# A change to a kernel

A Trainium2 kernel in raw Bass. Each change is traced through the code before it is run; then its result is given, and at the end why.

## The inputs

From the reference program:

~~~python
D_MODEL = 1024
BATCH = 1
SEQ = 512
DEPTH = 1
DEC_BATCH = 8
DEC_SEQ = 8
PAST_LEN = 4096
PAGE_SIZE = 128
BRANCH_W = 512
CHUNK = 128
GM_GROUPS = 8
GM_HD = BRANCH_W // GM_GROUPS
RW_HEADS = 8
RW_HD = BRANCH_W // RW_HEADS
RW_W_LORA = 64
RW_A_LORA = 64
RW_G_LORA = 128
RW_COLS = 3 * BRANCH_W + RW_W_LORA + RW_A_LORA + RW_G_LORA
XA_HEADS = 4
XA_HD = BRANCH_W // XA_HEADS
N_MEM = 256
N_BRANCH = 3
IN_COLS = 2 * BRANCH_W + RW_COLS + BRANCH_W + N_BRANCH * D_MODEL
IN_SPLITS = (BRANCH_W, 2 * BRANCH_W, 2 * BRANCH_W + RW_COLS, 3 * BRANCH_W + RW_COLS)
RW_SPLITS = (BRANCH_W, 2 * BRANCH_W, 3 * BRANCH_W, 3 * BRANCH_W + RW_W_LORA,
             3 * BRANCH_W + RW_W_LORA + RW_A_LORA)
N_GROUPS = 4
EXP_PER_GROUP = 8
EXP_TOPK = 2
EXP_FF = 512
RMS_EPS = 1e-6
LN_EPS = 1e-5
GN_EPS = 64e-5
kernel_name = "hybrid_gmlp_rwkv7_memxattn_hiermoe_step"
~~~

The reference program's inputs, by name, type and shape:

~~~text
x_prompt: float32 [1, 512, 1024]
x_sample: float32 [8, 8, 1024]
state_rwkv_S: float32 [1, 8, 8, 64, 64]
state_rwkv_shift: float32 [1, 8, 1792]
cache_mem_k: float32 [1, 8, 256, 4, 128]
cache_mem_v: float32 [1, 8, 256, 4, 128]
mem_prompt: float32 [1, 256, 1024]
norm1_g: float32 [1, 1024]
w_in: float32 [1, 1024, 6400]
gate_b: float32 [1, 3072]
gm_ln_g: float32 [1, 512]
gm_ln_b: float32 [1, 512]
gm_ws: float32 [1, 8, 128, 128]
gm_bs: float32 [1, 8, 128]
rw_mu: float32 [1, 1792]
rw_w0: float32 [1, 512]
rw_w2: float32 [1, 64, 512]
rw_a0: float32 [1, 512]
rw_a2: float32 [1, 64, 512]
rw_g2: float32 [1, 128, 512]
rw_k_k: float32 [1, 512]
rw_k_a: float32 [1, 512]
rw_r_k: float32 [1, 8, 64]
rw_lnx_g: float32 [1, 512]
rw_lnx_b: float32 [1, 512]
xa_wk: float32 [1, 1024, 512]
xa_wv: float32 [1, 1024, 512]
w_branch: float32 [1, 3, 512, 1024]
w_out: float32 [1, 1024, 1024]
norm2_g: float32 [1, 1024]
rg_w: float32 [1, 1024, 4]
rg_b: float32 [1, 4]
re_w: float32 [1, 4, 1024, 8]
re_b: float32 [1, 4, 8]
e_wg: float32 [1, 4, 8, 1024, 512]
e_wu: float32 [1, 4, 8, 1024, 512]
e_wd: float32 [1, 4, 8, 512, 1024]
final_g: float32 [1024]
~~~

## The kernel

This version passes the check below. Parts that the changes do not touch are left out, as marked.

~~~python
from contextlib import ExitStack
import concourse.bass as bass
import concourse.mybir as mybir
import numpy as np
from concourse.alu_op_type import AluOpType as ALU
ACT = mybir.ActivationFunctionType
AX = mybir.AxisListType
F32 = mybir.dt.float32
F32R = mybir.dt.float32r
I32 = mybir.dt.int32
U32 = mybir.dt.uint32
D = 1024
KD = D // 128
SEQ = 512
DB, DS = 8, 8
NS = DB * DS
NT = SEQ + NS
W = 512
NB = W // 128
TILES = [(128 * t, 128) for t in range(SEQ // 128)] + [(SEQ, NS)]
C = 64
NC = SEQ // C
RW = 3 * W + 256
RB = RW // 128
HD = 64
CH = 128
GG = 8
NM = 256
XH = 4
# ... lines 30 to 50 left out
    def done(self, instruction, name):
        assert self.names[self.next % len(self.names)] == name, (self.names[self.next % len(self.names)], name)
        self.next += 1
        instruction.then_inc(self.sem, 1)
    def wait(self, engine, name, i=0):
        value = i * len(self.names) + (self.ahead * len(self.names) + self.at[name])
        if isinstance(i, int):
            engine.wait_ge(self.sem, value)
        else:
            await_round(engine, self.sem, value)
# ... lines 61 to 64 left out
        self.engine, self.sem, self.base, self.n = engine, sem, 0, 0
# ... lines 66 to 76 left out
def unit_plan():
    chunks, units = [], []
    def add(kind, src, width, parts, tiles=KD):
        chunks.append((kind, src, width, tiles))
        step = width // parts
        for p in range(parts):
            n = sum(u[0] == kind for u in units)
            units.append((kind, n, len(chunks) - 1, p * step, (p + 1) * step, tiles))
# ... lines 85 to 92 left out
    for dp in range(D // 256):
        for b in range(3):
            add("merge", ("merge", (b, dp)), 256, 2, KD + NB)
    for c in range(D // W):
        add("out", ("out", c * W), W, 2)
    return chunks, units
def build(nc, x_prompt, x_sample, state_rwkv_S, state_rwkv_shift, cache_mem_k, cache_mem_v, mem_prompt,
# ... lines 100 to 104 left out
    ctx = ExitStack()
    with ctx:
# ... lines 107 to 109 left out
            cursor[0] += (nbytes + 63) // 64 * 64
            assert cursor[0] <= 229368, cursor[0]
            return at
        def sb(name, shape, dtype=F32, at=None):
            n = 4
            for s in shape[1:]:
                n *= s
# ... lines 117 to 123 stand in the diff
        before = sb("before", [128, 128])
        same_head = sb("same_head", [128, 128])
        low_s = sb("low_s", [128, 2, 64])
        up_s = sb("up_s", [128, 2, 64])
        up_i = sb("up_i", [128, 2, 64])
        own = sb("own", [128, DB])
        restart = sb("restart", [128, NT])
        par = sb("par", [128, P_END])
        bs_t = sb("bs_t", [128, GG])
        bs_s = sb("bs_s", [NS, GG])
        ssq = sb("ssq", [128, 8])
        rstd = sb("rstd", [128, 8])
        xnh_at = place(4 * KD * NT)
        xnl_at = place(4 * KD * NT)
        xnh = sb("xnh", [128, KD, NT], F32R, xnh_at)
        xnl = sb("xnl", [128, KD, NT], F32R, xnl_at)
# ... lines 140 to 151 left out
        rows = sb("rows", [P_GB + 24, 128], F32, z3 + 28672)
        okr = sb("bsn", [GG, 128], F32, z3 + 29184)
        pt = sb("pt", [128, RB, 585], F32, z + 18432)
# ... lines 155 to 209 left out
        wsn = sb("wsn", [NS, GG, NS], F32, z3 + 28672)
        wst = sb("wst", [NS, GG, NS], F32, z3 + 30720)
# ... lines 212 to 215 left out
        qt = sb("qt", [128, XH, NT], F32, z3)
        mn = sb("mn", [128, 2, D], F32, z3 + 9216)
        qm = sb("qm", [128, XH, NT], F32, z3 + 9216)
        mth = sb("mth", [128, KD, NM], F32R, z3 + 18432)
        mtl = sb("mtl", [128, KD, NM], F32R, z3 + 26624)
# ... lines 221 to 228 left out
        oh = sb("oh", [128, 3 * NB, NT], F32R, z3)
        ol = sb("ol", [128, 3 * NB, NT], F32R, z3 + 27648)
        mt = sb("mt", [128, KD, NT], F32, z)
        gate = [sb(f"gate{n}", [128, NT], F32, z + 18432 + 2304 * n) for n in range(2)]
        prod = sb("prod", [128, NT], F32, z + 18432 + 4608)
        assert z3 + 55296 <= 229368
        mh = sb("mh", [128, KD, NT], F32R, xnh_at)
        ml = sb("ml", [128, KD, NT], F32R, xnl_at)
# ... lines 237 to 241 left out
        xt2 = sb("xt2", [128, KD, NT], F32, z)
        g2b = sb("g2b", [128, D], F32, z + 18432)
        wr = sb("wr", [128, KD, NG + EX], F32, z + 22528)
# ... lines 245 to 279 left out
        xs = [sb("xs0", [128, KD, 2 * CAP], F32R, xnh_at + 32768), sb("xs1", [128, KD, 2 * CAP], F32R, z3 + 36864)]
# ... lines 281 to 299 left out
        xs32 = sb("xs32", [128, KD, CAP], F32, z3 + 36864)
# ... lines 301 to 306 left out
        chunks, units = unit_plan()
        RWKV_UNITS = 7
        kinds = [u[0] for u in units]
        first_unit = {k: kinds.index(k) for k in kinds}
# ... lines 311 to 319 left out
        hi_ready, lo_ready, unit_used = sem("hi_ready"), sem("lo_ready"), sem("unit_used")
        blocks_done = sem("blocks_done")
        state_ready = sem("state_ready")
        act_evac = Steps(sem("act_evac"), [u for u, k in enumerate(kinds) if k != "wv" and k != "out"])
        dve_evac = Steps(sem("dve_evac"), [u for u, k in enumerate(kinds) if k not in ("u", "v", "wk")])
# ... lines 325 to 331 left out
        act_r = Steps(sem("act_r"), [("row", n) for n in range(4)] + [("pt", b) for b in range(RB)] + ["tanh", "ad", "gd"]
                      + [(w, b) for b in range(NB) for w in ("z", "a")] + [("sq", b) for b in range(NB)] + ["root"]
                      + [(w, b) for b in range(NB) for w in ("e1", "e2", "e3")])
        dve_r = Steps(sem("dve_r"), ["prev"] + [("mixed", b) for b in range(RB)]
# ... lines 336 to 366 left out
        act_m = Steps(sem("act_m"), [("oh", n) for n in range(3)] + ["mh0", "mh1"])
        dve_m = Steps(sem("dve_m"), [("ol", n) for n in range(3)] + ["ml0", "ml1"])
# ... lines 369 to 392 left out
        def moe_sp(sp):
# ... lines 394 to 408 left out
            sp.wait_ge(hi_ready, len(units))
            sp.wait_ge(lo_ready, len(units))
            first(0, 0, 0)
            first(0, 1, 1)
            sp.wait_ge(unit_used, len(units))
# ... lines 414 to 444 left out
            sp.dma_start(y_sample.rearrange("b t d -> (b t) d"), h[0:NS, 4, :]).then_inc(stored, 16)
            sp.wait_ge(stored, 16 * (6 + NB + 5))
        def moe_pe(pe):
            dve_evac.wait(pe, len(units) - 1)
# ... lines 449 to 460 left out
            for t, (t0, tn) in enumerate(TILES):
                for k in range(KD):
                    mm = pe.matmul(psum[4][0:tn, 36 * t:36 * t + 36], xt2[:, k, t0:t0 + tn], wr[:, k, :],
                                   start=(k == 0), stop=(k == KD - 1))
# ... lines 465 to 475 left out
            with pe.Fori(0, ROUNDS) as i:
                for s in range(2):
                    await_round(pe, gathered[s], 16 * i + 16)
                    for k in range(KD):
# ... lines 480 to 483 left out
                    for q in range(4):
                        dve_e.wait(pe, ("lo", s, q), i)
                        for k in range(KD):
                            for part in (wh, wl):
                                mm = pe.matmul(psum[q // 2][:, 256 * (q % 2):256 * (q % 2) + 256], xs[s][:, k, :],
                                               part[:, q % 3, 256 * k:256 * k + 256],
                                               start=(k == 0 and part is wh), stop=(k == KD - 1 and part is wl))
# ... lines 491 to 504 left out
                    for q in (4, 5):
                        dve_e.wait(pe, ("lo", s, q), i)
                        for c in range(2):
                            for k in range(2):
                                for part in (wh, wl):
                                    mm = pe.matmul(psum[4 + c][:, :], hs[:, 2 * (q - 4) + k, :],
                                                   part[:, q % 3, 1024 * k + 512 * c:1024 * k + 512 * c + 512],
                                                   start=(q == 4 and k == 0 and part is wh), stop=(q == 5 and k == 1 and part is wl))
# ... lines 513 to 578 left out
        def e_part(part, q):
            return part[:, q % 3, :].rearrange("p (k n) -> p k n", n=256)
        def moe_dve(dve, seq):
            dve_evac.wait(dve, len(units) - 1)
# ... lines 583 to 605 left out
            seq(dve.tensor_tensor(lg[0:NS, 4, :], psum[4][0:NS, 4 * n36:5 * n36], rb[0:NS, :], ALU.add))
            dve_t.done(dve.tensor_copy(lg8[:, :, 0:NG], lg[:, :, 0:NG]), "lg")
            dve_t.wait(dve, "lg")
            def top(src, n):
                for t in range(5):
                    last = dve.max(mx[n][:, t, :], src[:, t, :])
                seq(last)
                for t in range(5):
                    last = dve.max_index(mi[n][:, t, :], mx[n][:, t, :], src[:, t, :])
                seq(last)
# ... lines 616 to 644 left out
            dve_t.done(dve.tensor_tensor(sel[0:NS, 4, :], oh12[0:NS, 0, 4, :], oh12[0:NS, 1, 4, :], ALU.add), "sel")
# ... lines 646 to 741 left out
                    pool_e.done(pool.tensor_copy(is_[:, s:s + 1], tab[:, :, :].rearrange("p j e -> p (j e)")[:, bass.ds(2 * i + s, 1)]), ("is", s))
# ... lines 743 to 765 left out
        def general_pe(pe):
            with pe.If(some_overflow(pe)):
                with pe.Fori(0, EX) as e:
                    with pe.Fori(0, MORE) as j:
                        r = MORE * e + j
                        await_round(pe, more_gathered, 16 * r + 16)
                        for k in range(KD):
# ... lines 773 to 776 left out
                        for n in range(2):
                            for k in range(KD):
                                mm = pe.matmul(psum[n][0:CAP, :], xs32[:, k, :], slots[n][:, FF * k:FF * k + FF],
                                               start=(k == 0), stop=(k == KD - 1))
# ... lines 781 to 829 left out
        block = ctx.enter_context(nc.Block())
        @block.sync
        def _(sp):
            def chunk(j):
                kind, (what, where), width, _ = chunks[j]
                if j >= 2:
                    last = max(n for n, u in enumerate(units) if u[2] == j - 2)
                    sp.wait_ge(hi_ready, last + 1)
                    sp.wait_ge(lo_ready, last + 1)
                slot = ring[:, j % 2, :]
                if what == "merge":
                    b, dp = where
                    c = COL_G + b * D + dp * 256
                    sp.dma_start(slot[:, 0:KD * 256].rearrange("p (k n) -> p k n", n=256),
                                 w_in_v[:, :, c:c + 256]).then_inc(slot_loaded[j % 2], 16)
                    sp.dma_start(slot[:, KD * 256:(KD + NB) * 256].rearrange("p (k n) -> p k n", n=256),
# ... lines 846 to 849 left out
                sp.dma_start(slot[:, 0:KD * width].rearrange("p (k n) -> p k n", n=width),
# ... lines 851 to 856 left out
            sp.dma_start(x_sb[0:NS, 4, :], x_sample.rearrange("b t d -> (b t) d")).then_inc(x_loaded, 16)
            sp.dma_start(g1b[:, :], norm1_g.to_broadcast([128, D])).then_inc(g1_loaded, 16)
            for at, src in ((P_MU, rw_mu), (P_W0, rw_w0), (P_A0, rw_a0), (P_KK, rw_k_k), (P_KA, rw_k_a),
                            (P_RK, rw_r_k.rearrange("a h n -> a (h n)")), (P_GB, gate_b)):
                v = src.rearrange("a (c p) -> (a c) p", p=128)
                sp.dma_start(rows[at:at + v.shape[0], :], v).then_inc(par_loaded, 16)
# ... lines 863 to 865 left out
            for b in range(DB):
                sp.dma_start(bs_s[DS * b:DS * b + DS, :], gm_bs[0, :, 0:DS].rearrange("g t -> t g"),
# ... lines 868 to 901 left out
            for b in range(DB):
                sp.dma_start(wsn[DS * b:DS * b + DS, :, DS * b:DS * b + DS],
                             gm_ws[0, :, 0:DS, 0:DS].rearrange("g t s -> t g s")).then_inc(diag_loaded, 16)
# ... lines 905 to 907 left out
            store(gmlp_v_out[0].rearrange("b t w -> (b t) w"), vg[0:NS, 4, :])
# ... lines 909 to 913 left out
            act_evac.wait(sp, first_unit["wk"] + 1)
            store(mem_k_out[0, 0].rearrange("(m p) h d -> p m (h d)", p=128), kn[:, :, :])
            chunk(9)
            dve_evac.wait(sp, first_unit["wv"] + 1)
            store(mem_v_out[0, 0].rearrange("(m p) h d -> p m (h d)", p=128), vn[:, :, :])
            for n in range(2 * DB):
                src = (cache_mem_k if n < DB else cache_mem_v)[0, n % DB].rearrange("(m p) h d -> p m (h d)", p=128)
                if n == 0:
                    sp.wait_ge(unit_used, first_unit["wv"] + 2)
# ... lines 923 to 930 left out
            sp.wait_ge(unit_used, first_unit["out"])
            for t in range(4):
                sp.dma_start(h[:, t, :], x_prompt[0, 128 * t:128 * t + 128, :]).then_inc(x2_loaded, 16)
            sp.dma_start(h[0:NS, 4, :], x_sample.rearrange("b t d -> (b t) d")).then_inc(x2_loaded, 16)
            moe_sp(sp)
        @block.tensor
# ... lines 937 to 951 stand in the diff
                                pe.matmul(part, w_h, xh_(k, cols), start=(k == 0), stop=False)
                                pe.matmul(part, w_h, xl_(k, cols), start=False, stop=False)
                                mm = pe.matmul(part, w_l, xh_(k, cols), start=False, stop=(k == nk - 1))
                        return mm
                    def xn_(t):
# ... lines 957 to 969 stand in the diff
                        out = banks[t // 2][0:tn, 256 * (t % 2):256 * (t % 2) + 256]
                        for k in range(KD):
                            w_h, w_l = whi[:, 256 * k:256 * k + 256], wlo[:, 256 * k:256 * k + 256]
                            pe.matmul(out, hi_[:, k, t0:t0 + tn], w_h, start=(k == 0), stop=False)
                            pe.matmul(out, lo_[:, k, t0:t0 + tn], w_h, start=False, stop=False)
                            mm = pe.matmul(out, hi_[:, k, t0:t0 + tn], w_l, start=False, stop=(k == KD - 1))
                else:
                    for m in range(2):
                        out = banks[0][:, 256 * m:256 * m + 256]
                        for k in range(KD):
# ... lines 980 to 982 left out
                            mm = pe.matmul(out, mth[:, k, 128 * m:128 * m + 128], w_l, start=False, stop=(k == KD - 1))
# ... lines 984 to 991 left out
            pe.transpose(psum[7][:, 0:npar], rows[0:npar, :], ident[0:npar, 0:npar])
# ... lines 993 to 999 left out
                    mm = pe.transpose(psum[n % 7][:, 128 * k:128 * k + tn],
                                      x_sb[0:tn, t, 512 * g + 128 * k:512 * g + 128 * k + 128], ident[0:tn, 0:tn])
                pe_n1.done(mm, ("turned", t, g))
            dve_n1.wait(pe, ("lo", 4, 1))
            act_n1.wait(pe, "bs")
            pe.wait_ge(rw_loaded, 16 * 8)
# ... lines 1006 to 1011 stand in the diff
            for n in range(4):
                for b in range(4 * n, min(4 * n + 4, RB)):
                    mm = pe.transpose(psum[n][0:9, 128 * (b % 4):128 * (b % 4) + 128], pt[:, b, 512:585:9], ident[:, :])
                pe_r.done(mm, f"shift_out{n}")
            act_r.wait(pe, "ad")
            act_r.wait(pe, ("row", 3))
            for b in range(NB):
                if b >= 2:
                    act_r.wait(pe, ("a", b - 2))
                for w, p in (("z", 0), ("a", 64)):
                    n = 4 + 2 * (b % 2) + p // 64
                    pe.matmul(psum[n][:, :], w2[p:p + 64, 128 * b:128 * b + 128], wa[p:p + 64, 0:SEQ], start=True, stop=True)
                    mm = pe.matmul(psum[n - 4][:, 0:NS], w2[p:p + 64, 128 * b:128 * b + 128], wa[p:p + 64, SEQ:NT],
# ... lines 1025 to 1027 left out
            for b in range(NB):
                act_r.wait(pe, ("sq", b))
                if b >= 2:
                    dve_r.wait(pe, ("cut", b - 2))
                n = 4 + 2 * (b % 2)
                pe.matmul(psum[n][:, :], same_head[:, :], o_gm[:, b, 0:SEQ], start=True, stop=True)
                mm = pe.matmul(psum[n + 1][:, 0:NS], same_head[:, :], o_gm[:, b, SEQ:NT], start=True, stop=True)
                pe_r.done(mm, ("heads", b))
            for b in range(NB):
                dve_r.wait(pe, ("rk", b))
# ... lines 1038 to 1042 left out
            dve_r.wait(pe, "bonus")
            def each_head():
                for b in range(NB):
                    for p in (0, 64):
                        yield b, slice(p, p + 64)
            def scores(pe_t, act_t, i, sample):
# ... lines 1049 to 1061 left out
                for src, bank, col in ((vc, 3, 0), (bc, 3, 256), (kc, 4, 0)):
                    for b, q in each_head():
                        pe.matmul(psum[bank][q, col + 64 * b:col + 64 * b + 64], src[q, b, :], i64[q, :], start=True, stop=True)
# ... lines 1065 to 1069 left out
                for n in levels:
# ... lines 1071 to 1073 left out
                    last = n == levels[-1]
                    for b, q in each_head():
                        if not last:
# ... lines 1077 to 1079 left out
                        elif last:
# ... lines 1081 to 1168 left out
            act_evac.wait(pe, first_unit["v"] + 1)
# ... lines 1170 to 1174 left out
            for g in range(GG):
                mm = pe.transpose(psum[2][0:NS, NS * g:NS * g + NS], wsn[:, g, :], ident[0:NS, 0:NS])
# ... lines 1177 to 1185 left out
            for t, (t0, tn) in enumerate(TILES):
                dve_g.wait(pe, ("o", t))
                if t >= 3:
                    act_g.wait(pe, ("o", t - 3))
                for b in range(NB):
                    mm = pe.transpose(psum[t % 3][:, 128 * b:128 * b + tn], ug[0:tn, t, 128 * b:128 * b + 128],
                                      ident[0:tn, 0:tn])
# ... lines 1193 to 1198 stand in the diff
                if n >= 2:
                    dve_x.wait(pe, ("lo", *MG[n - 2]))
                for k in range(4):
                    mm = pe.transpose(bank[:, 128 * k:128 * k + 128], mn[:, m, 512 * g + 128 * k:512 * g + 128 * k + 128],
                                      ident[:, :])
                pe_x.done(mm, ("mem", m, g))
            dve_x.wait(pe, ("lo", 1, 1))
            units_of("wk", "wv")
            act_evac.wait(pe, first_unit["wk"] + 1)
            dve_evac.wait(pe, first_unit["wv"] + 1)
# ... lines 1209 to 1213 left out
            def score(t, t0, tn):
                for x in range(XH):
                    mm = pe.matmul(psum[x // 2][0:tn, NM * (x % 2):NM * (x % 2) + NM], qt[:, x, t0:t0 + tn], ktm[:, x, :],
# ... lines 1217 to 1237 left out
            for b in range(DB):
# ... lines 1239 to 1249 left out
                for x in range(XH):
                    mm = pe.matmul(psum[x // 2][0:NS, NM * (x % 2):NM * (x % 2) + NM], qm[:, x, NS * b:NS * b + NS],
# ... lines 1252 to 1254 left out
            for n in range(8):
                mm = pe.transpose(psum[2][:, NS * n:NS * n + NS], prob[0:NS, n // 2, 128 * (n % 2):128 * (n % 2) + 128],
                                  ident[0:NS, 0:NS])
            pe_x.done(mm, "sturned")
            act_x.wait(pe, "sturned")
            for b in range(DB):
                pe.wait_ge(kv_loaded[b % 4], 16 * (b // 4 + 3))
                for x in range(XH):
                    for m in range(2):
                        mm = pe.matmul(psum[4][:, NS * x + DS * b:NS * x + DS * b + DS], kvs[:, b % 4, m, 128 * x:128 * x + 128],
                                       prt[:, 2 * x + m, DS * b:DS * b + DS], start=(m == 0), stop=(m == 1))
                pe_v.done(mm, ("v", b))
            act_x.wait(pe, "so")
            dve_m.wait(pe, ("ol", 2))
# ... lines 1269 to 1279 left out
        def unit_raw(u):
            _, _, j, c0, c1, tiles = units[u]
            width = chunks[j][2]
            return ring[:, j % 2, 0:tiles * width].rearrange("p (k n) -> p k n", n=width)[:, :, c0:c1]
        def unit_part(part, u):
            _, _, _, c0, c1, tiles = units[u]
# ... lines 1286 to 1291 stand in the diff
        def _(act):
            seq = Sequence(act, act_seq)
            upto = split_plan()
            def split(u):
                j = units[u][2]
                act.wait_ge(slot_loaded[j % 2], chunk_count(j))
# ... lines 1298 to 1312 left out
            for n, (t, g) in enumerate(TG):
                t0, tn = TILES[t]
                pe_n1.wait(act, ("turned", t, g))
                act_n1.done(act.activation(xnh[:, 4 * g:4 * g + 4, t0:t0 + tn],
                                           psum[n % 7][:, :].rearrange("p (k n) -> p k n", n=128)[:, :, 0:tn],
                                           ACT.Copy), ("hi", t, g))
# ... lines 1319 to 1325 stand in the diff
                act_r.done(act.activation(sho[:, 512 * n:512 * n + w_], psum[n][0:9, 0:w_], ACT.Copy), ("row", n))
            for b in range(RB):
                dve_r.wait(act, ("mixed", b))
                act_r.done(act.activation(pt[:, b, 0:NT], mix[b % 2][:, :], ACT.Copy), ("pt", b))
            act_r.wait(act, ("pt", RB - 1))
            act_r.done(act.activation(wa[0:64, :], pt[0:64, 12, 0:NT], ACT.Tanh), "tanh")
            act_r.done(act.activation(wa[64:128, :], pt[64:128, 12, 0:NT], ACT.Copy), "ad")
            act_r.done(act.activation(pt[:, 13, 0:NT], pt[:, 13, 0:NT], ACT.Sigmoid), "gd")
            for b in range(NB):
                for w, p, dst, c in (("z", 0, sig, P_W0), ("a", 64, aa, P_A0)):
# ... lines 1336 to 1339 left out
                    act.activation(dst[:, b, 0:SEQ], psum[n][:, :], ACT.Sigmoid, bias=par[:, c + b:c + b + 1])
                    act_r.done(act.activation(dst[:, b, SEQ:NT], psum[n - 4][:, 0:NS], ACT.Sigmoid,
                                              bias=par[:, c + b:c + b + 1]), (w, b))
            for b in range(NB):
                dve_r.wait(act, ("kk", b))
                act_r.done(act.activation(o_gm[:, b, :], o_rw[:, b, :], ACT.Square), ("sq", b))
            dve_r.wait(act, ("cut", NB - 1))
            act_r.done(act.activation(o_gm[:, :, :], o_gm[:, :, :], ACT.Sqrt), "root")
            for b in range(NB):
                dve_r.wait(act, ("sum", b))
                if b >= 1:
                    dve_r.wait(act, ("done", b - 1))
                act_r.done(act.activation(e1[:, :], tmp1[:, :], ACT.Exp, scale=-DECAY), ("e1", b))
                dve_r.wait(act, ("less", b))
                act_r.done(act.activation(tmp2[:, :], tmp2[:, :], ACT.Exp, scale=-DECAY), ("e2", b))
                act_r.done(act.activation(tmp1[:, :], tmp1[:, :], ACT.Exp, scale=DECAY), ("e3", b))
            dve_r.wait(act, "bonus")
            dve_r.wait(act, ("done", NB - 1))
            def block_start(i, act_t, cols, rcols, sg):
                act.activation(ar[:, :, 0, :], o_rw[:, :, cols], ACT.Copy)
                act_t.done(act.activation(ar[:, :, 1, :], rcols, ACT.Copy), "ar")
                act.activation(bc[:, :, :], o_gm[:, :, cols], ACT.Copy)
# ... lines 1362 to 1371 left out
            with act.Fori(0, NC) as i:
                await_round(act, blocks_done, i + 1)
                block_start(i, act_b, bass.ds(i * C, C), pt[:, 0:NB, bass.ds(i * C, C)], pt[:, 13, bass.ds(i * C, C)])
# ... lines 1375 to 1392 left out
            block_start(0, act_s, slice(SEQ, NT), pt[:, 0:NB, SEQ:NT], pt[:, 13, SEQ:NT])
# ... lines 1394 to 1404 left out
            act_s.done(act.activation(o_rw[:, :, SEQ:NT], heads3(psum[7][:, 256:512]), ACT.Copy), "out")
            for u in range(first_unit["u"], first_unit["v"] + 2):
                upto(u + 3, split)
                act.wait_ge(unit_used, u + 1)
                if u == first_unit["u"]:
                    act.wait_ge(stored, 16 * (3 + NB))
# ... lines 1411 to 1419 stand in the diff
                act_g.done(act.activation(wt[:, 4 * n:4 * n + 4, :], psum[n][:, :].rearrange("p (g n) -> p g n", n=128),
                                          ACT.Copy), f"w{n}")
            pe_g.wait(act, "ws")
            act_g.done(act.activation(wst[:, :, :], psum[2][0:NS, :].rearrange("p (g n) -> p g n", n=NS), ACT.Copy), "ws")
            dve_g.wait(act, "var")
            act_g.done(act.activation(mv[:, :, 1], mv[:, :, 1], ACT.Sqrt), "root")
            for t, (t0, tn) in enumerate(TILES):
                pe_g.wait(act, ("turned", t))
                act_g.done(act.activation(o_gm[:, :, t0:t0 + tn],
                                          psum[t % 3][:, :].rearrange("p (b n) -> p b n", n=128)[:, :, 0:tn], ACT.Copy), ("o", t))
            for u in range(first_unit["q"], first_unit["q"] + 2):
# ... lines 1431 to 1437 stand in the diff
                                          psum[6 + n % 2][:, :].rearrange("p (k n) -> p k n", n=128), ACT.Copy), ("hi", m, g))
            for u in range(first_unit["wk"], first_unit["wv"] + 2):
                upto(min(u + 3, len(units)), split)
# ... lines 1441 to 1447 stand in the diff
                                          psum[6 + m][:, :].rearrange("p (x n) -> p x n", n=128), ACT.Copy), f"kt{m}")
            def exps(name, tn):
                dve_x.wait(act, ("max", name) if name is not None else "smax")
                for x in range(XH):
                    e = act.activation(prob[0:tn, x, :], psum[x // 2][0:tn, NM * (x % 2):NM * (x % 2) + NM], ACT.Exp,
                                       bias=smx[0:tn, 1, x:x + 1], scale=128 ** -0.5, accum_out=smx[0:tn, 2, x:x + 1])
# ... lines 1454 to 1466 left out
            exps(None, NS)
            pe_x.wait(act, "sturned")
            act_x.done(act.activation(prt[:, :, 0:NS], psum[2][:, :].rearrange("p (n t) -> p n t", t=NS), ACT.Copy), "sturned")
            pe_v.wait(act, ("v", DB - 1))
            act_x.done(act.activation(o_xa[:, :, SEQ:NT], psum[4][:, 0:XH * NS].rearrange("p (x t) -> p x t", t=NS),
                                      ACT.Copy), "so")
            act_x.wait(act, "so")
            for n, o in enumerate((o_gm, o_rw, o_xa)):
                act_m.done(act.activation(oh[:, NB * n:NB * n + NB, :], o[:, :, :], ACT.Copy), ("oh", n))
            for u in range(first_unit["merge"], first_unit["out"]):
                upto(min(u + 3, len(units)), split)
                act.wait_ge(unit_used, u + 1)
                n = units[u][1]
                b, d = (n // 2) % 3, 2 * (n // 6) + n % 2
# ... lines 1481 to 1488 stand in the diff
                act_m.done(act.activation(mh[:, 4 * n:4 * n + 4, :], mt[:, 4 * n:4 * n + 4, :], ACT.Copy), f"mh{n}")
            for u in range(first_unit["out"], len(units)):
                upto(min(u + 3, len(units)), split)
            moe_act(act, seq)
        @block.vector
        def _(dve):
# ... lines 1495 to 1509 left out
                                                     ALU.mult, ALU.mult), ("xn", t))
            act_n1.wait(dve, "par")
            dve_n1.done(dve.tensor_scalar(par[:, P_OK:P_END], par[:, P_KA:P_KA + 4], -1.0, 1.0, ALU.mult, ALU.add), "ok")
            for n, (t, g) in enumerate(TG):
                t0, tn = TILES[t]
                act_n1.wait(dve, ("hi", t, g))
# ... lines 1516 to 1522 stand in the diff
            for b in range(RB):
                last = dve.tensor_copy(samples(b)[:, :, 0], psum[6][:, DB * b:DB * b + DB])
            dve_r.done(last, "prev")
# ... lines 1526 to 1537 stand in the diff
            act_evac.wait(dve, RWKV_UNITS - 1)
            for b in range(RB):
                m = mix[b % 2]
                if b >= 2:
                    act_r.wait(dve, ("pt", b - 2))
                m_s = m[:, SEQ:NT].rearrange("p (s t) -> p s t", t=DS)
                dve.tensor_tensor(m[:, 0:SEQ], pt[:, b, 0:SEQ], pt[:, b, 1:SEQ + 1], ALU.subtract)
                seq(dve.tensor_tensor(m_s, samples(b)[:, :, 0:DS], samples(b)[:, :, 1:DS + 1], ALU.subtract))
                mu = par[:, P_MU + b:P_MU + b + 1]
                dve.scalar_tensor_tensor(m[:, 0:SEQ], m[:, 0:SEQ], mu, pt[:, b, 1:SEQ + 1], ALU.mult, ALU.add)
                dve_r.done(dve.scalar_tensor_tensor(m_s, m_s, mu, samples(b)[:, :, 1:DS + 1], ALU.mult, ALU.add), ("mixed", b))
            for b in range(NB):
                act_r.wait(dve, ("pt", NB + b))
                dve_r.done(dve.tensor_scalar(o_rw[:, b, :], pt[:, NB + b, 0:NT], par[:, P_KK + b:P_KK + b + 1], None, ALU.mult),
                           ("kk", b))
            for b in range(NB):
                pe_r.wait(dve, ("heads", b))
                n = 4 + 2 * (b % 2)
                dve.tensor_scalar(o_gm[:, b, 0:SEQ], psum[n][:, :], 1e-24, None, ALU.max)
                dve_r.done(dve.tensor_scalar(o_gm[:, b, SEQ:NT], psum[n + 1][:, 0:NS], 1e-24, None, ALU.max), ("cut", b))
            act_r.wait(dve, "root")
            seq(dve.reciprocal(o_gm[:, :, :], o_gm[:, :, :]))
            dve_r.done(dve.tensor_tensor(o_rw[:, :, :], o_rw[:, :, :], o_gm[:, :, :], ALU.mult), "unit")
            dve_r.wait(dve, "unit")
            for b in range(NB):
                r_, k_ = pt[:, b, 0:NT], pt[:, NB + b, 0:NT]
                if b >= 1:
                    dve_r.wait(dve, ("done", b - 1))
                dve_r.done(dve.tensor_tensor_scan(tmp1[:, :], restart[:, :], sig[:, b, :], 0.0, ALU.mult, ALU.add), ("sum", b))
                dve_r.wait(dve, ("sum", b))
                dve_r.done(dve.tensor_tensor(tmp2[:, :], tmp1[:, :], sig[:, b, :], ALU.subtract), ("less", b))
                dve_r.wait(dve, ("less", b))
# ... lines 1570 to 1572 left out
                dve_r.done(dve.scalar_tensor_tensor(sig[:, b, :], r_, par[:, P_RK + b:P_RK + b + 1], k_, ALU.mult, ALU.mult),
# ... lines 1574 to 1576 left out
                dve_r.wait(dve, ("rk", b))
                dve.tensor_copy(wcp[:, b, :], e1[:, C - 1:SEQ:C])
                dve.tensor_copy(wcs[:, b, :], e1[:, SEQ + DS - 1:NT:DS])
# ... lines 1580 to 1582 left out
                dve_r.done(dve.scalar_tensor_tensor(o_rw[:, b, :], o_rw[:, b, :], -1.0, tmp2[:, :], ALU.mult, ALU.mult),
                           ("done", b))
            dve_r.wait(dve, ("done", NB - 1))
            pe_r.wait(dve, ("bonus", NB - 1))
            dve_r.done(dve.tensor_copy(bon[:, :, :], psum[0][:, 0:NB * (NC + 1)].rearrange("p (c b) -> p c b", b=NB)), "bonus")
            dve_r.wait(dve, "bonus")
# ... lines 1589 to 1594 left out
            def masks(i, pe_t, dve_t, levels, m):
# ... lines 1596 to 1606 left out
                for n in levels:
                    pe_t.wait(dve, ("level", n), i)
                    lv = psum[0][:, :].rearrange("p (b x n) -> p b x n", x=2, n=C)
                    if n != levels[-1]:
                        last = dve.tensor_copy(ptt[:, :, 0, :], lv[:, :, 0, :])
                    if n > 0:
                        dve_t.wait(dve, ("level", n - 1), i)
                        last = dve.tensor_tensor(ptt[:, :, 1, :], ptt[:, :, 1, :], lv[:, :, 1, :], ALU.add)
                    dve_t.done(last, ("level", n))
# ... lines 1616 to 1629 left out
            with dve.Fori(0, NC) as i:
                seq.enter(i, 10)
                await_round(dve, blocks_done, i + 1)
                dve.tensor_copy(kc[:, :, :], pt[:, NB:2 * NB, bass.ds(i * C, C)])
                dve_b.done(dve.tensor_copy(vc[:, :, :], pt[:, 2 * NB:3 * NB, bass.ds(i * C, C)]), "copied")
# ... lines 1635 to 1647 left out
            dve.tensor_copy(kc[:, :, :], pt[:, NB:2 * NB, SEQ:NT])
            dve_s.done(dve.tensor_copy(vc[:, :, :], pt[:, 2 * NB:3 * NB, SEQ:NT]), "copied")
# ... lines 1650 to 1653 left out
            def keep_own(name, dst):
                for b in range(NB):
                    pe_s.wait(dve, (name, b))
                    seq(dve.tensor_tensor(big[b][:, :, :], heads3(psum[1 + b][:, :]), own_, ALU.mult))
                    dve_s.done(dve.tensor_reduce(dst[:, b, :], big[b][:, :, :].rearrange("p s i -> p i s"), AX.X, ALU.add),
# ... lines 1659 to 1666 left out
            for b in range(NB):
                if b >= 2:
                    pe_s.wait(dve, ("sn", b - 2))
                for n, src in enumerate((ut, vt)):
                    last = dve.tensor_tensor(big[2 * (b % 2) + n][:, :, :], src[:, b, :].unsqueeze(1).to_broadcast([128, DB, HD]),
                                             own_, ALU.mult)
                dve_s.done(last, ("spread", b))
# ... lines 1674 to 1686 left out
            for u in range(first_unit["u"], first_unit["v"] + 2):
                upto(u + 3, split)
                dve.wait_ge(unit_used, u + 1)
            act_evac.wait(dve, first_unit["v"] + 1)
# ... lines 1691 to 1703 left out
            for t, (_, tn) in enumerate(TILES):
                pe_g.wait(dve, ("s", t))
                if t >= 1:
                    dve_g.wait(dve, ("o", t - 1))
                bias = (bs_s if t == 4 else bs_t)[0:tn, :].unsqueeze(2).to_broadcast([tn, GG, HD])
                seq(dve.tensor_tensor(heads3(gtmp[0:tn, :]), heads3(psum[3 + t][0:tn, :]), bias, ALU.add))
                dve_g.done(dve.tensor_tensor(ug[0:tn, t, :], ug[0:tn, t, :], gtmp[0:tn, :], ALU.mult), ("o", t))
            for u in range(first_unit["q"], first_unit["q"] + 2):
                upto(u + 3, split)
                dve.wait_ge(unit_used, u + 1)
# ... lines 1714 to 1723 stand in the diff
                dve_x.done(dve.tensor_tensor(mtl[cut], psum[6 + n % 2][:, :].rearrange("p (k n) -> p k n", n=128),
                                             mth[cut].bitcast(F32), ALU.subtract), ("lo", m, g))
            for u in range(first_unit["wk"], first_unit["wv"] + 2):
                upto(min(u + 3, len(units)), split)
# ... lines 1728 to 1734 stand in the diff
                                             psum[g][0:tn, :].rearrange("p (x n) -> p x n", n=NM), AX.X, ALU.max)
                seq(last)
                dve_x.done(dve.tensor_scalar(smx[0:tn, 1, :], smx[0:tn, 0, :], -(128 ** -0.5), None, ALU.mult), name)
            def normalise(tn, name):
                seq(dve.reciprocal(smx[0:tn, 3, :], smx[0:tn, 2, :]))
                dve_x.done(dve.tensor_tensor(prob[0:tn, :, :], prob[0:tn, :, :],
                                             smx[0:tn, 3, :].unsqueeze(2).to_broadcast([tn, XH, NM]), ALU.mult), name)
# ... lines 1742 to 1749 left out
            for x in range(XH):
                last = dve.tensor_copy(qm[:, x, :].rearrange("p (b n) -> p b n", n=NS + DS)[:, :, 0:DS],
                                       qt[:, x, SEQ:NT].rearrange("p (b n) -> p b n", n=DS))
            dve_x.done(last, "qm")
# ... lines 1754 to 1757 left out
            maxima(NS, "smax")
            act_x.wait(dve, "sp")
            normalise(NS, "sp")
            dve_x.done(dve.tensor_copy(smx[0:NS, 0, :], smx[0:NS, 1, :]), "sturned")
            for n, o in enumerate((o_gm, o_rw, o_xa)):
                act_m.wait(dve, ("oh", n))
                dve_m.done(dve.tensor_tensor(ol[:, NB * n:NB * n + NB, :], o[:, :, :], oh[:, NB * n:NB * n + NB, :].bitcast(F32),
                                             ALU.subtract), ("ol", n))
# ... lines 1766 to 1780 stand in the diff
                dve_evac.done(last, u)
            for n in range(2):
                act_m.wait(dve, f"mh{n}")
                dve_m.done(dve.tensor_tensor(ml[:, 4 * n:4 * n + 4, :], mt[:, 4 * n:4 * n + 4, :],
                                             mh[:, 4 * n:4 * n + 4, :].bitcast(F32), ALU.subtract), f"ml{n}")
            for u in range(first_unit["out"], len(units)):
                upto(min(u + 3, len(units)), split)
# ... lines 1788 to 1794 stand in the diff
                hv = h[0:NS, 4, c0:c0 + 256]
                dve_evac.done(dve.tensor_tensor(hv, hv, banks[2][0:NS, 0:256], ALU.add), u)
            moe_dve(dve, seq)
        @block.gpsimd
        def _(pool):
            seq = Sequence(pool, pool_seq)
# ... lines 1801 to 1815 left out
            for p in (0, 64):
                select(own[p:p + 64, :], [[-DS, DB]], 0, 1, ALU.is_ge, 0.0)
                select(own[p:p + 64, :], [[DS, DB]], DS - 1, -1, ALU.is_ge, 0.0)
            for m, sign, op in ((low_s, 1, ALU.is_gt), (up_s, -1, ALU.is_gt), (up_i, -1, ALU.is_ge)):
# ... lines 1820 to 1822 left out
                seq(pool.tensor_tensor(m[:, 1, :].rearrange("p (b s) -> p b s", s=DS), m[:, 0, :].rearrange("p (b s) -> p b s", s=DS),
                                       own[:, :].unsqueeze(2).to_broadcast([128, DB, DS]), ALU.mult))
            seq(pool.memset(restart[:, :], 1.0))
            seq(pool.memset(restart[:, 0:SEQ:C], 0.0))
            pool.memset(restart[:, SEQ:NT:DS], 0.0).then_inc(consts_ready, 1)
            def bonus(src):
                return pool.tensor_tensor(bv[:, :, :], vt[:, :, :], src.unsqueeze(2).to_broadcast([128, NB, C]), ALU.mult)
            dve_r.wait(pool, "bonus")
# ... lines 1831 to 1842 left out
            pool_g.done(pool.affine_select(out=wsn[:, :, :], in_=wsn[:, :, :], compare_op=ALU.is_ge, fill=0.0, base=0,
                                           pattern=[[0, GG], [-1, NS]], channel_multiplier=1), "causal")
# ... lines 1845 to 1849 left out
_OUTS = [(1, SEQ, D), (DB, DS, D), (1, 1, 2 * NB, HD, HD), (1, 1, RW), (1, 1, NM, XH, 128), (1, 1, NM, XH, 128),
         (1, DB, 2 * NB, HD, HD), (1, DB, RW), (1, DB, DS, W)]
# ... lines 1852 to 1867 left out
~~~

## The check

Each version is built for the chip and then run in the instruction-level simulator with its race detector on. The run must end, and the outputs must be finite and agree with the reference within bounds. A version can fail by a data race, a semaphore race, a deadlock, NaN or inf, wrong values, a read of memory that it has not written, or a refusal by the build. The simulator fills memory that was never written with NaN and refuses most reads of bytes that still belong to an earlier tile.

## Change 1, to the kernel above

~~~diff
--- before.py
+++ after.py
@@ -117,7 +117,16 @@
             return nc.alloc_sbuf_tensor_at(name, shape, dtype, offset=place(n) if at is None else at)
         def sem(name):
             return ctx.enter_context(nc.semaphore(name))
-        psum = [ctx.enter_context(nc.psum_tensor(f"bank{b}", [128, 512], F32)) for b in range(8)]
+        banks8 = ctx.enter_context(nc.psum_tensor("bank", [128, 8, 512], F32))
+        psum = [banks8[:, b, :] for b in range(8)]
+        def pair(u, m):
+            return banks8[:, 4 * (u % 2) + 2 * m:4 * (u % 2) + 2 * m + 2, :]
+        def prompt_of(u, m):
+            return pair(u, m)[:, :, 0:256]
+        def sample_of(u, m):
+            return pair(u, m)[:, 1, 256:256 + NS]
+        def two(ap):
+            return ap.rearrange("p (a n) -> p a n", a=2)
         ident = sb("ident", [128, 128])
         i64 = sb("i64", [128, 64])
         ones = sb("ones", [128, 128])
@@ -937,15 +946,15 @@
         def _(pe):
             def unit(u):
                 kind, n, _, c0, c1, tiles = units[u]
-                banks = psum[3 * (u % 2):3 * (u % 2) + 3]
+                banks = psum[4 * (u % 2):4 * (u % 2) + 4]
                 whi, wlo = (t[:, u % 3, :] for t in (wh, wl))
                 pe.wait_ge(lo_ready, u + 1)
                 for e in (act_evac, dve_evac):
                     if u >= 2 and u - 2 in e.at:
                         e.wait(pe, u - 2)
                 if kind in ("rwkv", "q", "merge"):
-                    def rows(tile0, wcols, nk, xh_, xl_, out512, out64):
-                        for part, cols in ((out512, slice(0, SEQ)), (out64, slice(SEQ, NT))):
+                    def rows(tile0, wcols, nk, xh_, xl_, m):
+                        for part, cols in ((pair(u, m)[:, 0, 0:256], slice(0, 256)), (pair(u, m)[:, 1, 0:320], slice(256, NT))):
                             for k in range(nk):
                                 w_h = whi[:, (tile0 + k) * (c1 - c0) + wcols:(tile0 + k) * (c1 - c0) + wcols + 128]
                                 w_l = wlo[:, (tile0 + k) * (c1 - c0) + wcols:(tile0 + k) * (c1 - c0) + wcols + 128]
@@ -957,13 +966,11 @@
                         return lambda k, cols: t[:, k, cols]
                     if kind == "merge":
                         b = (n // 2) % 3
-                        rows(0, 0, KD, xn_(xnh), xn_(xnl), banks[0][:, :], banks[2][:, 0:NS])
-                        mm = rows(KD, 0, NB, lambda k, c: oh[:, NB * b + k, c], lambda k, c: ol[:, NB * b + k, c],
-                                  banks[1][:, :], banks[2][:, NS:2 * NS])
+                        rows(0, 0, KD, xn_(xnh), xn_(xnl), 0)
+                        mm = rows(KD, 0, NB, lambda k, c: oh[:, NB * b + k, c], lambda k, c: ol[:, NB * b + k, c], 1)
                     else:
                         for m in range(2):
-                            mm = rows(0, 128 * m, KD, xn_(xnh), xn_(xnl), banks[m][:, :],
-                                      banks[2][:, NS * m:NS * m + NS])
+                            mm = rows(0, 128 * m, KD, xn_(xnh), xn_(xnl), m)
                 elif kind in ("u", "v", "out"):
                     hi_, lo_ = (mh, ml) if kind == "out" else (xnh, xnl)
                     for t, (t0, tn) in enumerate(TILES):
@@ -1006,6 +1013,7 @@
             for b in range(RB):
                 mm = pe.transpose(psum[6][:, DB * b:DB * b + DB], shn[:, 128 * b:128 * b + 128], ident[0:DB, 0:DB])
             pe_r.done(mm, "shift_in")
+            dve_r.wait(pe, "prev")
             units_of("rwkv")
             act_evac.wait(pe, RWKV_UNITS - 1)
             dve_evac.wait(pe, RWKV_UNITS - 1)
@@ -1193,6 +1201,8 @@
                 pe_g.done(mm, ("turned", t))
             act_g.wait(pe, ("o", 4))
             units_of("q")
+            act_evac.wait(pe, first_unit["q"] + 1)
+            dve_evac.wait(pe, first_unit["q"] + 1)
             pe.wait_ge(mem_loaded, 32)
             for n, (m, g) in enumerate(MG):
                 bank = psum[6 + n % 2]
@@ -1286,6 +1296,8 @@
             return part[:, u % 3, 0:tiles * (c1 - c0)].rearrange("p (k n) -> p k n", n=c1 - c0)
         def chunk_count(j):
             return sum(16 * (2 if chunks[n][0] == "merge" else 1) for n in range(j % 2, j + 1, 2))
+        def samples(b):
+            return pt[:, b, SEQ + 1:585].rearrange("p (s t) -> p s t", t=DS + 1)
         def heads3(ap):
             return ap.rearrange("p (h n) -> p h n", n=64)
         @block.scalar
@@ -1319,7 +1331,9 @@
             for u in range(RWKV_UNITS):
                 upto(min(u + 3, RWKV_UNITS), split)
                 act.wait_ge(unit_used, u + 1)
-                act_evac.done(act.activation(pt[:, 2 * u, 1:SEQ + 1], psum[3 * (u % 2)][:, :], ACT.Copy), u)
+                act.activation(two(pt[:, 2 * u, 1:SEQ + 1]), prompt_of(u, 0), ACT.Copy)
+                act_evac.done(act.activation(samples(2 * u)[:, :, 1:DS + 1], sample_of(u, 0).rearrange("p (s t) -> p s t", t=DS),
+                                             ACT.Copy), u)
             for n in range(4):
                 pe_r.wait(act, f"shift_out{n}")
                 w_ = min(512, RW - 512 * n)
@@ -1411,9 +1425,9 @@
                 _, n, _, c0, c1, _ = units[u]
                 dst = ug if kinds[u] == "u" else vg
                 for m in range(2):
-                    act.activation(dst[:, 2 * m:2 * m + 2, c0:c1], psum[3 * (u % 2) + m][:, :].rearrange("p (t n) -> p t n", n=256),
+                    act.activation(dst[:, 2 * m:2 * m + 2, c0:c1], psum[4 * (u % 2) + m][:, :].rearrange("p (t n) -> p t n", n=256),
                                    ACT.Gelu_apprx_tanh)
-                act_evac.done(act.activation(dst[0:NS, 4, c0:c1], psum[3 * (u % 2) + 2][0:NS, 0:256],
+                act_evac.done(act.activation(dst[0:NS, 4, c0:c1], psum[4 * (u % 2) + 2][0:NS, 0:256],
                                              ACT.Gelu_apprx_tanh), u)
             for n in range(2):
                 pe_g.wait(act, f"w{n}")
@@ -1431,7 +1445,8 @@
                 upto(u + 3, split)
                 act.wait_ge(unit_used, u + 1)
                 n = units[u][1]
-                act_evac.done(act.activation(qt[:, 2 * n, 0:SEQ], psum[3 * (u % 2)][:, :], ACT.Copy), u)
+                act.activation(two(qt[:, 2 * n, 0:SEQ]), prompt_of(u, 0), ACT.Copy)
+                act_evac.done(act.activation(qt[:, 2 * n, SEQ:NT], sample_of(u, 0), ACT.Copy), u)
             for n, (m, g) in enumerate(MG):
                 pe_x.wait(act, ("mem", m, g))
                 act_x.done(act.activation(mth[:, 4 * g:4 * g + 4, 128 * m:128 * m + 128],
@@ -1441,7 +1456,7 @@
                 if kinds[u] == "wk":
                     act.wait_ge(unit_used, u + 1)
                     act_evac.done(act.activation(kn[:, :, units[u][3]:units[u][4]],
-                                                 psum[3 * (u % 2)][:, :].rearrange("p (m n) -> p m n", n=256), ACT.Copy), u)
+                                                 psum[4 * (u % 2)][:, :].rearrange("p (m n) -> p m n", n=256), ACT.Copy), u)
             for m in range(2):
                 pe_x.wait(act, f"kt{m}")
                 act_x.done(act.activation(ktm[:, :, 128 * m:128 * m + 128],
@@ -1481,8 +1496,8 @@
                 bias = par[:, P_GB + KD * b + d:P_GB + KD * b + d + 1]
                 if n >= 2:
                     dve_evac.wait(act, u - 2)
-                act.activation(gate[n % 2][:, 0:SEQ], psum[3 * (u % 2)][:, :], ACT.Sigmoid, bias=bias)
-                act_evac.done(act.activation(gate[n % 2][:, SEQ:NT], psum[3 * (u % 2) + 2][:, 0:NS], ACT.Sigmoid, bias=bias), u)
+                act.activation(two(gate[n % 2][:, 0:SEQ]), prompt_of(u, 0), ACT.Sigmoid, bias=bias)
+                act_evac.done(act.activation(gate[n % 2][:, SEQ:NT], sample_of(u, 0), ACT.Sigmoid, bias=bias), u)
             dve_evac.wait(act, first_unit["out"] - 1)
             act.wait_ge(unit_used, first_unit["out"])
             for n in range(2):
@@ -1516,7 +1531,6 @@
                 dve_n1.done(dve.tensor_tensor(xnl[:, 4 * g:4 * g + 4, t0:t0 + tn],
                                               psum[n % 7][:, :].rearrange("p (k n) -> p k n", n=128)[:, :, 0:tn],
                                               xnh[:, 4 * g:4 * g + 4, t0:t0 + tn].bitcast(F32), ALU.subtract), ("lo", t, g))
-            samples = lambda b: pt[:, b, SEQ + 1:585].rearrange("p (s t) -> p s t", t=DS + 1)
             dve_n1.wait(dve, ("lo", 4, 1))
             seq(dve.memset(pt[:, :, 0:1], 0.0))
             pe_r.wait(dve, "shift_in")
@@ -1526,12 +1540,9 @@
             for u in range(RWKV_UNITS):
                 upto(min(u + 3, RWKV_UNITS), split)
                 dve.wait_ge(unit_used, u + 1)
-                banks = psum[3 * (u % 2):3 * (u % 2) + 3]
-                dve.tensor_copy(pt[:, 2 * u + 1, 1:SEQ + 1], banks[1][:, :])
-                for m in range(2):
-                    last = dve.tensor_copy(samples(2 * u + m)[:, :, 1:DS + 1],
-                                           banks[2][:, NS * m:NS * m + NS].rearrange("p (s t) -> p s t", t=DS))
-                dve_evac.done(last, u)
+                dve.tensor_copy(two(pt[:, 2 * u + 1, 1:SEQ + 1]), prompt_of(u, 1))
+                dve_evac.done(dve.tensor_copy(samples(2 * u + 1)[:, :, 1:DS + 1],
+                                              sample_of(u, 1).rearrange("p (s t) -> p s t", t=DS)), u)
             dve_evac.wait(dve, RWKV_UNITS - 1)
             dve_r.wait(dve, "prev")
             pe_r.wait(dve, "shift_out3")
@@ -1714,10 +1725,9 @@
                 if u == first_unit["q"]:
                     act_g.wait(dve, ("o", 4))
                     dve.wait_ge(stored, 16 * (4 + NB))
-                n, banks = units[u][1], psum[3 * (u % 2):3 * (u % 2) + 3]
-                dve.tensor_copy(qt[:, 2 * n + 1, 0:SEQ], banks[1][:, :])
-                dve_evac.done(dve.tensor_copy(qt[:, 2 * n:2 * n + 2, SEQ:NT],
-                                              banks[2][:, 0:2 * NS].rearrange("p (m t) -> p m t", t=NS)), u)
+                n = units[u][1]
+                dve.tensor_copy(two(qt[:, 2 * n + 1, 0:SEQ]), prompt_of(u, 1))
+                dve_evac.done(dve.tensor_copy(qt[:, 2 * n + 1, SEQ:NT], sample_of(u, 1)), u)
             for n, (m, g) in enumerate(MG):
                 act_x.wait(dve, ("hi", m, g))
                 cut = (slice(None), slice(4 * g, 4 * g + 4), slice(128 * m, 128 * m + 128))
@@ -1728,7 +1738,7 @@
                 if kinds[u] == "wv":
                     dve.wait_ge(unit_used, u + 1)
                     dve_evac.done(dve.tensor_copy(vn[:, :, units[u][3]:units[u][4]],
-                                                  psum[3 * (u % 2)][:, :].rearrange("p (m n) -> p m n", n=256)), u)
+                                                  psum[4 * (u % 2)][:, :].rearrange("p (m n) -> p m n", n=256)), u)
             def maxima(tn, name):
                 for g in range(2):
                     last = dve.tensor_reduce(smx[0:tn, 0, 2 * g:2 * g + 2],
@@ -1766,15 +1776,15 @@
             for u in range(first_unit["merge"], first_unit["out"]):
                 upto(min(u + 3, len(units)), split)
                 act_evac.wait(dve, u)
-                n, banks = units[u][1], psum[3 * (u % 2):3 * (u % 2) + 3]
+                n = units[u][1]
                 b, d = (n // 2) % 3, 2 * (n // 6) + n % 2
                 if n == 0:
                     dve_m.wait(dve, ("ol", 2))
                 else:
                     dve_evac.wait(dve, u - 1)
                 dst = mt[:, d, :] if b == 0 else prod[:, :]
-                dve.tensor_tensor(dst[:, 0:SEQ], gate[n % 2][:, 0:SEQ], banks[1][:, :], ALU.mult)
-                last = dve.tensor_tensor(dst[:, SEQ:NT], gate[n % 2][:, SEQ:NT], banks[2][:, NS:2 * NS], ALU.mult)
+                dve.tensor_tensor(two(dst[:, 0:SEQ]), two(gate[n % 2][:, 0:SEQ]), prompt_of(u, 1), ALU.mult)
+                last = dve.tensor_tensor(dst[:, SEQ:NT], gate[n % 2][:, SEQ:NT], sample_of(u, 1), ALU.mult)
                 if b > 0:
                     seq(last)
                     last = dve.tensor_tensor(mt[:, d, :], mt[:, d, :], prod[:, :], ALU.add)
@@ -1788,7 +1798,7 @@
                 dve.wait_ge(unit_used, u + 1)
                 dve.wait_ge(x2_loaded, 16 * 5)
                 c0 = chunks[units[u][2]][1][1] + units[u][3]
-                banks = psum[3 * (u % 2):3 * (u % 2) + 3]
+                banks = psum[4 * (u % 2):4 * (u % 2) + 4]
                 for m in range(2):
                     hv = h[:, 2 * m:2 * m + 2, c0:c0 + 256]
                     dve.tensor_tensor(hv, hv, banks[m][:, :].rearrange("p (t n) -> p t n", n=256), ALU.add)
~~~

### Trace

1. Hunks in order.
   - Allocation: eight `bank{b}` tensors become one `[128, 8, 512]` tensor, with helpers `pair`, `prompt_of`, `sample_of` and `two`.
   - PE `unit`: the bank stride goes from 3 to 4, and `rows` writes `pair(u, m)`.
   - Merge and other `rows` calls pass `m`.
   - PE adds `dve_r.wait(pe, "prev")`, and after `units_of("q")` adds waits on both evac counters.
   - `samples` moves to shared scope.
   - ACT evacuations of rwkv, u/v, q, wk and merge change, and so do DVE evacuations of rwkv, q, wv, merge and out.

2. Space and AP form. 8 × 512 × 4 = 16384 bytes per partition is all of PSUM, the same amount that eight 2 KiB banks took. `banks8[:, b, :]` is a 2-D view, which is sliced again as `psum[n][:, 0:npar]`. Slicing a view already occurs with `dst = mt[:, d, :]` followed by `dst[:, 0:SEQ]`. Bank b starts at byte 2048·b, so every `psum[b]` still covers exactly one bank.

3. Column map of `rows`. Slice(0, 256) goes to the first bank's columns 0:256. Slice(256, 576) has 320 columns and goes to the second bank's 0:320. Tokens 256..511 land in 0:256 and tokens 512..575 in 256:320. `prompt_of` reads `[:, :, 0:256]` as [128, 2, 256], matching `two(...)` of 512 elements. `sample_of` reads `[:, 1, 256:320]`, which is 64 = NS. Each matmul stays inside one bank with at most 512 columns.

4. Accumulation groups. The Trainium skill's PSUM page says that a start clears written bits over the whole 2 KiB bank in the written quadrants. Does a start now disturb an open group? In the units that use `rows`, each of the four banks holds one group per unit: k = 0 starts, and the last k stops. None shares a bank, where before two groups took turns in `banks[2]`. The returned `mm` is the last matmul of the second part, so `unit_used` follows both.

5. Bank conflicts between evacuating engines. For u = 0, ACT reads banks 0,1 and DVE banks 2,3. For u = 1 they read 4,5 and 6,7. Meanwhile PE fills the other four. Unit u+2 waits for evac u on each engine that has it. The merge has ACT on pair 0 and DVE on pair 1. A two-bank read in one instruction is allowed on this chip by the advanced-details page.

6. Start of the rwkv units. Bank 6 holds `shift_in`, and unit 1 now writes banks 4..7. PE waits `dve_r` "prev", which DVE signals after copying bank 6. Could that wait close a cycle? DVE needs `("lo", 4, 1)`, a memset and `pe_r` "shift_in" before it. PE has already issued "shift_in", the other two are DVE's own, and DVE's splits come after. Bank 7 holds the parameter transpose. DVE waits `act_n1` "par" before its lo loop, and PE waits `("lo", 4, 1)` and `act_n1` "bs", so ACT's reads are over.

7. `pt` writers. ACT now writes `samples(2u)[:, :, 1:9]`, interleaved with column 0, which DVE wrote as "prev". Unit 0 starts only after "prev", and ACT evacuates only after `unit_used`, so the two are ordered even if ranges are taken coarsely. Even rows 0..12 come from ACT and odd rows 1..13 from DVE, so all 14 are filled. PE's `pt[:, b, 512:585:9]` reads columns 512, 521, ..., 584, after both `evac.wait(pe, RWKV_UNITS - 1)`. DVE's mixing loop waits `act_evac` 6 before reading the even rows.

8. After the rwkv units. `shift_out` uses banks 0..3, last held by unit 6, and the z/a matmuls use 4..7, last held by unit 5, with their sample parts in 0..3 after `act_r` ("row", 3). Both evac counters reaching unit 6 cover both units.

9. Units u and v are 7..10: banks 4,5,6, then 0,1,2, then the same again. Bank 6 is new for unit 7. Is a read by the sample stage still open? The PE lines just before are left out. Unit 7 waits `lo_ready` 8, however. The printed rwkv loops cap `upto` at RWKV_UNITS = 7, and the next printed `upto` on ACT stands after `act_s` "out" and on DVE after the sample work. Barring a split in the unseen lines, reads by either engine are over. ACT reads `psum[4*(u%2)+m]` for m = 0, 1 and +2 for the sample, matching PE's `banks[t // 2]`.

10. Gating stage. Scores go to `psum[3+t]`, banks 3..7, after `act_evac` v+1 = 10. The turning uses banks 0..2. PE waits `dve_g ("o", t)` for each t and `act_g ("o", 4)` before unit 11 takes banks 4..7 and unit 12 takes 0..3. No read of 3..7 is left.

11. q to memory transposes. Unit 11's pair 1 is banks 6,7, exactly what `psum[6 + n % 2]` overwrites. The added waits on both counters at unit 12 order this. Can they hang? DVE's first q evac needs `act_g ("o", 4)` and `stored` 16·(4+NB), the latter fed by the store of `vg`. ACT's and DVE's evac code waits on no memory transpose. SP's lines 909 to 913 are left out, though nothing printed makes the `vg` store or chunk loads wait for `pe_x`.

12. `qt` overlay. ACT now also writes `qt[:, 0, 512:576]` and `qt[:, 2, 512:576]`, bytes 2048..2303 and 6656..6911 from z3. DVE alone waits `stored` at this point. Do these bytes overlap the `vg` row being stored? The placement of `vg` is left out. Were it at z3, its tile 4 would be bytes 8192..10239, touching only `qt[:, 3]`, which DVE writes after the wait. That agrees with ACT having written bytes 0..2047 and 4608..6655 with no such wait. The remaining uncertainty lies in that unseen offset.

13. Readers of ACT's `qt` samples. PE's scores follow `act_evac` wk+1. DVE's `qm` copy reads x = 0 and 2. DVE has earlier waited `act_x ("hi", m, g)`, completed by ACT after its q evacuations in a strict FIFO queue. That closes the cross-engine read.

14. wk and wv, units 13..16, use bank 4, 0, 4, 0. ACT and DVE read `psum[4 * (u % 2)]`. Unit 13 waits both evacs of 11, unit 14 of 12, unit 15 `act_evac` of 13, and unit 16 of 14. The `kt` transposes in banks 6,7 follow `dve_x ("lo", 1, 1)`.

15. Merge starts at unit 17, banks 4..7. PE waits `act_x` "so" and `dve_m ("ol", 2)`, which stand after all attention reads on ACT and DVE. In DVE's tensor_tensor only `prompt_of` or `sample_of` is in PSUM, so one PSUM input. Shapes are [128, 2, 256] on all three operands, and [128, 64] for the sample.

16. Out, units 41..44, uses `banks[0..2]` of the four-bank set on PE and DVE alike. Expert work waits `dve_evac` of unit 44, so banks are free.

17. Weighing. The layout and indices agree between every writer and reader, and the new bank sharings at 6 and 7 are ordered. The riskiest new access is PE's memory transpose into banks 6,7 after unit 11, closed by `dve_evac.wait(pe, first_unit["q"] + 1)`. Residual doubt is the unseen `vg` offset and the sample-stage lines. The forecast is a pass.

Verdict before the run: it passes the check (chance of passing: 90 in 100).

### Result

The version passed the check. It also gave the right result on a Trainium2 chip.

## Why change 1 passed

A near version failed with a data race:

~~~text
PsumBankConflict: PSUM bank conflict (core 0): Activation READ(bank) and the earlier DVE READ(bank) both use PSUM bank 1, partitions 0-31, and nothing orders them: the earlier instruction is DVE instruction #39 and engine Activation is only synchronized with DVE instructions through #35.
Prior Instruction I-7152 : DVE TensorCopy out=[dt.float32@pt_77_set+514:[[8190, 128], [9, 8], [1, 8]]] in=[dt.float32@bank_set+768:[[4096, 128], [1, 64]]] 
Current Instruction I-6264 : ACT Activation wait:S[unit_used]>=1 out=[dt.float32@pt_77_set+1:[[8190, 128], [1, 512]]] in=[dt.float32@bank_set:[[4096, 128], [512, 2], [1, 256]], 0, 1, 0] func=ActivationFunctionType.Copy  update:S[act_evac]++1
~~~

From that version to this one (the hunks that bear on the fault; one other is left out):

~~~diff
--- before.py
+++ after.py
@@ -1297,4 +1297,6 @@
         def chunk_count(j):
             return sum(16 * (2 if chunks[n][0] == "merge" else 1) for n in range(j % 2, j + 1, 2))
+        def samples(b):
+            return pt[:, b, SEQ + 1:585].rearrange("p (s t) -> p s t", t=DS + 1)
         def heads3(ap):
             return ap.rearrange("p (h n) -> p h n", n=64)
@@ -1330,5 +1332,7 @@
                 upto(min(u + 3, RWKV_UNITS), split)
                 act.wait_ge(unit_used, u + 1)
-                act_evac.done(act.activation(two(pt[:, 2 * u, 1:SEQ + 1]), prompt_of(u, 0), ACT.Copy), u)
+                act.activation(two(pt[:, 2 * u, 1:SEQ + 1]), prompt_of(u, 0), ACT.Copy)
+                act_evac.done(act.activation(samples(2 * u)[:, :, 1:DS + 1], sample_of(u, 0).rearrange("p (s t) -> p s t", t=DS),
+                                             ACT.Copy), u)
             for n in range(4):
                 pe_r.wait(act, f"shift_out{n}")
@@ -1527,5 +1532,4 @@
                                               psum[n % 7][:, :].rearrange("p (k n) -> p k n", n=128)[:, :, 0:tn],
                                               xnh[:, 4 * g:4 * g + 4, t0:t0 + tn].bitcast(F32), ALU.subtract), ("lo", t, g))
-            samples = lambda b: pt[:, b, SEQ + 1:585].rearrange("p (s t) -> p s t", t=DS + 1)
             dve_n1.wait(dve, ("lo", 4, 1))
             seq(dve.memset(pt[:, :, 0:1], 0.0))
@@ -1538,7 +1542,6 @@
                 dve.wait_ge(unit_used, u + 1)
                 dve.tensor_copy(two(pt[:, 2 * u + 1, 1:SEQ + 1]), prompt_of(u, 1))
-                for m in range(2):
-                    last = dve.tensor_copy(samples(2 * u + m)[:, :, 1:DS + 1], sample_of(u, m).rearrange("p (s t) -> p s t", t=DS))
-                dve_evac.done(last, u)
+                dve_evac.done(dve.tensor_copy(samples(2 * u + 1)[:, :, 1:DS + 1],
+                                              sample_of(u, 1).rearrange("p (s t) -> p s t", t=DS)), u)
             dve_evac.wait(dve, RWKV_UNITS - 1)
             dve_r.wait(dve, "prev")
@@ -1725,5 +1728,4 @@
                 n = units[u][1]
                 dve.tensor_copy(two(qt[:, 2 * n + 1, 0:SEQ]), prompt_of(u, 1))
-                dve.tensor_copy(qt[:, 2 * n, SEQ:NT], sample_of(u, 0))
                 dve_evac.done(dve.tensor_copy(qt[:, 2 * n + 1, SEQ:NT], sample_of(u, 1)), u)
             for n, (m, g) in enumerate(MG):
~~~

The easiest break is two engines evacuating one PSUM bank at once. `rows` now puts tokens 256 to 511 and the 64 sample tokens of half m in the second bank of `pair(u, m)`, so `prompt_of(u, m)` and `sample_of(u, m)` share that bank. In the rwkv and q loops ACT and DVE both start on `unit_used` of u + 1, with nothing ordering them against each other; in the merge loop DVE first waits `act_evac` of u.

The near version let DVE copy `sample_of(u, m)` for both m. Its message shows this for unit 0: the DVE read at `bank_set+768` is 512 + 256, bank 1, while ACT reads `[512, 2], [1, 256]`, banks 0 and 1. The message states that two such unordered reads are a conflict, and the Trainium skill's PSUM page says that reads against reads on one bank and quadrant collide too.

The passing version has ACT copy `sample_of(u, 0)` and DVE only `sample_of(u, 1)`. Unit 0 then gives ACT banks 0 and 1 and DVE banks 2 and 3. The q units are divided the same way; the near version's q copy likely had the same fault, though the message names only unit 0. The original kernel left both rwkv and q samples, in `banks[2]`, to DVE alone. The reuse of banks 6 and 7 is ordered by `dve_r.wait(pe, "prev")` and the two waits after `units_of("q")`.

The trace in hindsight. The forecast was right. Step 5 decided it, by giving ACT one pair and DVE the other; step 7 confirmed the matching split of `samples`. The closing step ranked the memory transposes into banks 6 and 7 as riskiest, while the near version failed inside a pair. Step 13 has a firmer closure than queue order: the memory transposes stand after `act_evac.wait(pe, first_unit["q"] + 1)`, and ACT's "hi" waits for them. Steps 9, 11 and 12 rested on left-out lines: the sample stage, the stores and the offset of `vg`. The pass settles those for the simulator, with no race or hang found; the separate chip run gave the right result.

To carry over. When a new PSUM layout puts two outputs in one bank, list for each bank which engines read it, and check that one engine does all the reads or that a wait orders them, since two unordered reads of a bank and quadrant also conflict.
